# A change to a kernel

A Trainium2 kernel in raw Bass. Each change is traced through the code before it is run; then its result is given, and at the end why.

## The inputs

From the reference program:

~~~python
D_MODEL = 1024
BATCH = 1
SEQ = 256
DEPTH = 1
CONV_W = D_MODEL
CONV_K = 3
M_HEADS = 8
M_V = D_MODEL
M_DV = M_V // M_HEADS
M_DK = M_DV // 2
M_QK = M_HEADS * M_DK
QK_CONV_K = 4
CHUNK = 64
P_HEADS = 8
N_KEYS = 128
N_EXPERTS = N_KEYS * N_KEYS
P_TOPK = 16
P_DQ = 256
P_DKH = P_DQ // 2
P_BLOCK = 128
EPS = 1e-6
_IN_SIZES = (CONV_W, CONV_W, CONV_W, M_QK, M_QK, M_V, M_V, M_HEADS, M_HEADS, D_MODEL, D_MODEL)
IN_WIDTH = sum(_IN_SIZES)
SPLIT_IDX = tuple(int(s) for s in np.cumsum(_IN_SIZES)[:-1])
HEAD_DIM = 64
N_ATTN_HEADS = 8
ATTN_WIDTH = N_ATTN_HEADS * HEAD_DIM
LRU_WIDTH = D_MODEL - ATTN_WIDTH
N_LRU_BLOCKS = 8
LRU_BLOCK = LRU_WIDTH // N_LRU_BLOCKS
MIX_WIDTH = ATTN_WIDTH + LRU_WIDTH
IN_WIDTH_2 = 3 * ATTN_WIDTH + 2 * LRU_WIDTH
CONV_WIDTH = 4
LRU_C = 8.0
D_FF = 4 * D_MODEL
BLOCK_Q = 128
_drawn_inputs = setup_inputs
def setup_inputs(seed=0):
    out = dict(first_inputs(seed))
    for name, value in second_inputs(seed + 1).items():
        if name != "x":
            out[name + "_2"] = value
    return out
def setup_inputs(seed=0):
    import zlib
    import numpy as np
    out = dict(_drawn_inputs(seed))
    spreads = {}
    factors = {'norm1_pre': 2.814,
     'norm1_post': 3.609,
     'b_igate': 64.0,
     'mh_norm_w': 6.229,
     'norm2_post': 8.0,
     'norm1_g_2': 4.39,
     'conv_b_2': 6.39,
     'b_rg_2': 37.788,
     'b_ig_2': 31.492,
     'q_norm_g_2': 8.0,
     'k_norm_g_2': 8.0,
     'norm2_g_2': 9.342}
    for name, (base, spread) in spreads.items():
        noise = np.random.default_rng([zlib.crc32(name.encode()), seed]).standard_normal(out[name].shape)
        drawn = base * np.exp(spread * noise) if base else spread * noise
        out[name] = __import__('jax').numpy.asarray(drawn.astype(out[name].dtype))
    for name, factor in factors.items():
        out[name] = (out[name] * factor).astype(out[name].dtype)
    return out
~~~

## The kernel

This version passes the check below. Parts that the changes do not touch are left out, as marked.

~~~python
import numpy as np
import concourse.bass as bass
from concourse import mybir
from contextlib import ExitStack
f32 = mybir.dt.float32
bf16 = mybir.dt.bfloat16
f32r = mybir.dt.float32r
u32 = mybir.dt.uint32
ALU = mybir.AluOpType
AF = mybir.ActivationFunctionType
AX = mybir.AxisListType
EPS = 1e-6
NEG = -1.0e30
LOWEST = -3.4e38
T, D = 256, 1024
NS = 5
NB = 3
NG = 11
NGB = 8
H2 = [slice(0, 512), slice(512, 1024)]
class Own:
# ... lines 22 to 25 left out
    def inc(self, s=None, value=None):
        s = self.order if s is None else s
        self.counts[s.name] = self.counts.get(s.name, 0) + 1
        assert value is None or value == self.counts[s.name], (s.name, value, self.counts[s.name])
        self.now = (s, self.counts[s.name])
        return s, 1
# ... lines 32 to 35 left out
def plan_loads():
# ... lines 37 to 62 left out
    for nm, key, c0 in rest:
        plan(nm, key, 0, c0, 8, "cols")
# ... lines 65 to 81 left out
    at = {(name[0], 2 * name[1] + c): n for n, (name, i, c, kind) in enumerate(chunks)}
    behind = {chunks[at[place] + 2][1]: step for step, place in enumerate(ADA_AT)}
    moved, ordered = {}, []
    for i, load in enumerate(loads):
# ... lines 86 to 92 left out
def lay_out(inputs):
    packed = np.empty((len(LOADS), 128, 2048), np.float32)
    for i, (_, key, r0, c0, blocks, cols) in enumerate(LOADS):
# ... lines 96 to 99 left out
    rows_uv = np.concatenate([np.asarray(inputs["peer_u"][0]), np.asarray(inputs["peer_v"][0])], axis=1)
    return {"weights": packed, "w_if": np.ascontiguousarray(w_if), "peer_uv": rows_uv}
def build_program(nc, A, out):
    ctx = ExitStack()
    def sem(name):
        return ctx.enter_context(nc.semaphore(name))
    def sb(name, shape, dt=f32):
        return ctx.enter_context(nc.sbuf_tensor(name, shape, dt))
    loads, chunks = LOADS, CHUNKS
    load_at = {o[0]: i for i, o in enumerate(loads)}
    chunk_at = {}
    for n, (name, i, c, kind) in enumerate(chunks):
# ... lines 112 to 118 stand in the diff
        "x", "params0", "params1", "gate_bias", "w_if", "block_diag", "norm_bcast", "norms2", "out")]
    s_chunk, s_tr, s_ada0, s_adaR, s_gate, s_mlb, s_mlqk, s_mlo, s_score, s_comb, s_lgt, s_cum, s_val, s_lrug, s_first = [
        sem("s_" + n) for n in ("chunk", "transposed", "ada0_mm", "ada_mm", "gates_mm", "ml_bcast", "ml_qk", "ml_out",
                                "score_mm", "combine", "logits", "cums", "values", "lru_gates", "first_half")]
    (s_act, s_hi, s_fhi, s_nsq, s_nsd, s_cs, s_h, s_pad, s_silu, s_gx, s_v, s_mlw, s_hm, s_c, s_sig, s_sgm, s_sk, s_q,
     s_sct, s_ex, s_gelu, s_dg, s_lamx, s_v2, s_xl, s_rgt, s_w1, s_a2s, s_glg, s_relu, s_k0, s_xn) = [sem("s_" + n) for n in (
# ... lines 125 to 127 left out
    (s_vec, s_lov, s_flv, s_pc, s_acc, s_var, s_nrm, s_S1, s_hv, s_conv, s_gpre, s_gr, s_cols, s_mlW, s_mlS, s_den,
     s_accR, s_adab, s_u, s_ya, s_m1, s_mix, s_x1, s_y1, s_ei, s_dot, s_wgt, s_lamv, s_lam, s_qkt, s_xlc, s_qk2,
     s_idb, s_clip, s_spl, s_la, s_a2, s_lin, s_gl, s_lrum, s_gsq, s_xo, s_nmax, s_nbr, s_h2s, s_hu, s_rd, s_ei8) = [sem("s_" + n) for n in (
        "vec", "lo_vec", "feat_lo", "params", "ada0_acc", "var", "normed", "S1", "h_vec", "conv", "gate_pre",
        "gate_rows", "gate_cols", "ml_W", "ml_S", "den", "ada_acc", "ada_bc", "u", "ya", "m1", "mix", "x1", "y1n",
        "ei", "dot", "wgt", "lam_v", "lam", "qk_t", "xl_conv", "qkT2", "ident_b", "logit_clip", "softplus", "log_a",
        "a2", "lru_in", "gl", "lru_mul", "g_sq", "xo", "neg_max", "norm_bcast_read", "h2_done", "h_gained", "rstd_diag", "first_experts")]
    s_pool, s_flp, s_id, s_const, s_wbd, s_iu = [sem("s_" + n) for n in (
        "pool", "mix_lo", "ident", "consts", "wbd0", "iu")]
    def counted(*steps):
        at = {}
        for name, n in steps:
            for i in range(n):
                at[name, i] = len(at) + 1
        return at
    TR = counted(("p0", 1), ("x", 4), ("gates", 1), ("p1", 1), ("hm", 8), ("sk", 2), ("h2", 2), ("skb", 2), ("h2b", 2), ("h3", 4), ("qk2", 4),
                 ("h4", 4))
    FHI = counted(("h", 4), ("wif", 1), ("ya", 8), ("ym", 8), ("mix", 8), ("h2", 4), ("h3", 4), ("val_a", 4),
                  ("lru", 2), ("val_b", 4), ("h4", 4), ("g", 32))
    FLV = counted(("h", 4), ("h2", 4), ("h3", 4), ("val", 8), ("h4", 4))
    FLP = counted(("wif", 1), ("ya", 8), ("ym", 8), ("mix", 8), ("lru", 2), ("g", 32))
    NORM = counted(("x", 2), ("hm", 1), ("y1", 2), ("h2", 2), ("y2a", 1), ("h3a", 1), ("y2b", 1), ("h3b", 1), ("q2", 2),
                   ("k2", 2), ("h4", 2))
    SQ = counted(("x", 2), ("y1", 4), ("h2", 4), ("y2a", 2), ("h3a", 2), ("y2b", 2), ("h3b", 2), ("q2", 2), ("k2", 2),
                 ("h4", 4))
    NORM |= {(m, a): NORM[m + "ab"[a], 0] for m in ("y2", "h3") for a in range(2)}
    SQ |= {(m, 2 * a + j): SQ[m + "ab"[a], j] for m in ("y2", "h3") for a in range(2) for j in range(2)}
    TR |= {(m, 2 + i): TR[m + "b", i] for m in ("sk", "h2") for i in range(2)}
    for table in (TR, FHI, FLV):
        table |= {("h4", 2 * a + g): table["h4", 0] + 2 * g + a for g in (1, 0) for a in (1, 0)}
    FIRST = counted(("wo1", 1), ("q", 2), ("y2", 1), ("wp", 1))
# ... lines 159 to 176 stand in the diff
        return s_ring[SLOT[i]], 16 * SLOT[:i + 1].count(SLOT[i])
    ring = [sb(f"ring{i}", [128, 2048]) for i in range(NS)]
    whi = [sb(f"whi{i}", [128, 1024], f32r) for i in range(NB)]
    wlo = [sb(f"wlo{i}", [128, 1024], f32r) for i in range(NB)]
    xs = sb("xs", [128, 2, D])
    bc0 = sb("bc0", [128, D])
# ... lines 183 to 190 stand in the diff
    cs = sb("cs", [128, 8])
    sm = sb("sm", [128, 160])
    gb = sb("gb", [8, 2])
    tri = sb("tri", [128, 2, 128])
    warm = sb("warm", [128, 2])
    iota16 = sb("iota16", [128, 16])
    mneg = sb("mneg", [128, 128], bf16)
    identb = sb("identb", [128, 128], bf16)
    banks = [ctx.enter_context(nc.psum_tensor(f"bank{i}", [128, 512], f32)) for i in range(8)]
    stage = ExitStack()
    def st(name, shape, dt=f32):
        return stage.enter_context(nc.sbuf_tensor(name, shape, dt))
# ... lines 203 to 211 left out
    xn = st("xn", [128, 2, D])
    gates = st("gates", [8, 4, T])
    ones8 = st("ones8", [8, T])
    scr = st("scr", [128, 1664])
    accd = st("accd", [128, 2, 1024])
    nb = st("nb", [128, D])
# ... lines 218 to 223 stand in the diff
    hfh = feats.enter_context(nc.sbuf_tensor("hfh", [128, 8, T], f32r))
    hfl = feats.enter_context(nc.sbuf_tensor("hfl", [128, 8, T], f32r))
    h2t = st("h2t", [128, 2, D])
    qT = st("qT", [128, 2, T])
# ... lines 228 to 230 left out
    rx = st("rx", [128, 3, 40])
    pku = st("pku", [128, 64], u32)
    ei = st("ei", [128, 2, 128], u32)
# ... lines 234 to 239 stand in the diff
    mxl = st("mxl", [128, 8, T], f32r)
    qk_t = st("qk_t", [128, 2, 2, 512])
    v2 = st("v2", [128, 2, 512])
# ... lines 243 to 261 left out
    bc = [bc0[:, :], bcs[:, 1, :], bcs[:, 0, :], bcs[:, 2, :]]
# ... lines 263 to 281 left out
    P0 = [(0, rows(A["c"][0])), (8, rows(A["b_ada"][0])), (56, rows(A["norm1_pre"][0])),
          (64, A["conv_a_w"][0].rearrange("j (r p) -> (j r) p", p=128)),
          (88, A["conv_qk_w"][0].rearrange("j (r p) -> (j r) p", p=128))]
    P1 = [(0, rows(A["norm1_post"][0])), (8, rows(A["mh_norm_w"][0])), (16, rows(A["norm2_pre"][0])),
          (24, rows(A["norm2_post"][0])), (32, rows(A["norm1_g_2"][0])),
          (40, A["conv_w_2"][0].rearrange("j (r p) -> (j r) p", p=128)), (56, rows(A["conv_b_2"][0])),
          (60, rows(A["b_rg_2"][0])), (64, rows(A["b_ig_2"][0])), (68, rows(A["lru_lambda_2"][0])),
          (72, rows(A["norm2_g_2"][0]))]
# ... lines 290 to 300 stand in the diff
        if kind == "cols":
            v = s[:, :, 128 * c:128 * c + 128]
        elif kind == "rows":
            v = s[:, 2 * c:2 * c + 2, :]
        elif kind == "wide":
            v = s[:, :, 512 * c:512 * c + 512]
        else:
            v = s[:, c:c + 1, :]
        hi = whi[n % NB][:, :].rearrange("p (a b) -> p a b", a=v.shape[1])
        lo = wlo[n % NB][:, :].rearrange("p (a b) -> p a b", a=v.shape[1])
# ... lines 311 to 317 stand in the diff
        o = Own(s_chunk)
        frees = [()] * 8
        def bank(b):
# ... lines 321 to 323 left out
        def transposes(pb, srcs, n, *mark):
            for i, src in enumerate(srcs):
                r = e.transpose(pb[:, n * i:n * i + n], src, ident[0:src.shape[0], 0:src.shape[0]])
            r.then_inc(*o.inc(s_tr, TR[mark]))
        def split_done(n):
            e.wait_ge(s_hi, n + 1)
            e.wait_ge(s_lov, n + 1)
# ... lines 331 to 334 left out
        def product(name, f, b, xh, xl_, by_k=None):
# ... lines 336 to 343 left out
            e.wait_ge(s_lov, n + 1)
# ... lines 345 to 347 left out
        def part(n, k0, two, xh, xl_, start, stop, by_k=None, first=None, between=None):
# ... lines 349 to 356 left out
            def lows(a):
                e.wait_ge(s_lov, n + 1)
# ... lines 359 to 363 left out
            if first:
                lows(0).then_inc(*o.inc(s_first, first))
# ... lines 366 to 376 left out
        def scaled_features(a, src, pb, g, mark, shifted=False):
# ... lines 378 to 386 left out
        transposes(banks[7], [rows0[0:120, :]], 120, "p0", 0)
# ... lines 388 to 437 left out
        pb = bank(7)
# ... lines 439 to 447 left out
        transposes(bank(6), [rows1[0:82, :]], 82, "p1", 0)
# ... lines 449 to 476 left out
        def ada_sum(sec):
            e.wait_ge(s_accR, 4 * sec + 4)
            for half in range(2):
# ... lines 480 to 482 left out
                frees[6 + half] = ((s_adab, 2 * sec + half + 1),)
# ... lines 484 to 525 left out
        for f in range(8):
            product("wm", f, f % 4, yh, yl, None if f else ym_ready)
            frees[f % 4] = ((s_mix, f + 1),)
# ... lines 529 to 534 left out
        token_product("wo1", 0, 1, hh, hl, first=FIRST["wo1", 0])
        for i, b in enumerate((4, 5, 0, 1)):
# ... lines 537 to 539 left out
        def keys(g):
            transposes(bank(2 + g % 2), [slot(n_sk)[:, 4 * g + f, :] for f in range(4)], 128, "sk", g)
            frees[2 + g % 2] = ((s_sk, g + 1),)
        keys(0)
# ... lines 544 to 550 stand in the diff
            pb = bank(3)
            e.wait_ge(s_q, Q_DONE[h, 1])
            half_scores(h, 0, pb, 0)
            half_scores(h, 1, pb, 256).then_inc(*o.inc(s_score, SC_DONE[h, 1]))
            frees[3] = ((s_sct, SC_DONE[h, 1]),)
        def twice(v):
            return v.unsqueeze(1).to_broadcast([128, 2, 128])
        def query(g):
            product("wq", g, g % 3, hfh, hfl)
            frees[g % 3] = ((s_q, g + 3),)
        def shifts(two):
            e.wait_ge(s_adab, 4)
            for g in range(2):
                pb = bank(two[g])
                for i in range(4):
                    k = 4 * g + i
                    e.matmul(pb[:, 128 * i:128 * i + 128], bcs[:, 1, 128 * k:128 * k + 128], ident[:, :], start=i == 0,
                             stop=False, skip_group_check=True)
        def features(a, two):
            for g in range(2):
                e.wait_ge(s_hu, 2 * a + g + 1)
                e.wait_ge(s_rd, a + 1)
                scaled_features(a, h2t[:, a, :], banks[two[g]], g, "h2", True)
                frees[two[g]] = ((s_flv, FLV["h2", 2 * a + g]),)
        def first_scores(c, b):
            pb = bank(b)
            e.wait_ge(s_sk, 1)
            e.wait_ge(s_q, 1 + c)
            e.matmul(pb[:, 0:128], qT[:, c, 0:128], skT[:, c, :], start=True, stop=True).then_inc(*o.inc(s_score, 1 + c))
            frees[b] = ((s_sct, 1 + c),)
# ... lines 581 to 587 left out
        for c in range(2):
            hi, lo = split_done(WQ0 + c)
            q = bank(c)[:, 0:256].rearrange("p (r t) -> p r t", r=2)
            for k in range(8):
                e.wait_ge(s_fhi, FHI["h2", k // 4])
                e.wait_ge(s_flv, FLV["h2", k // 4])
# ... lines 594 to 599 left out
            r.then_inc(*o.inc(s_first, FIRST["q", c]))
            frees[c] = ((s_q, 1 + c),)
# ... lines 602 to 604 left out
        for f in range(2):
            e.wait_ge(s_fhi, FHI["h2", 3])
            e.wait_ge(s_flv, FLV["h2", 3])
            query(f)
        pb = bank(2)
        e.wait_ge(s_q, Q_DONE[0, 1])
        half_scores(0, 1, pb, 0).then_inc(*o.inc(s_score, SC_DONE[0, 1]))
        frees[2] = ((s_sct, SC_DONE[0, 1]),)
# ... lines 613 to 618 stand in the diff
                pb = bank(two[g])
                e.wait_ge(s_hu, 4 + 2 * a + g + 1)
                e.wait_ge(s_rd, 2 + a + 1)
                scaled_features(a, h2t[:, a, :], pb, g, "h3")
                frees[two[g]] = ((s_flv, FLV["h3", 2 * a + g]),)
        for n, (a, h) in enumerate(ITS):
            for k in range(16):
                i = 16 * n + k
                e.wait_ge(s_dg, i + 1)
                for j in range(2):
                    r = e.matmul(acc[a][j][:, :], dg[:, i % 4, :], expert_rows(i)[:, 1024 + 512 * j:1536 + 512 * j],
                                 start=h == 0 and k == 0, stop=h == 7 and k == 15)
# ... lines 631 to 641 stand in the diff
                frees[4 + 2 * a + j] = ((s_y1, 5 + 2 * a + j), (s_nsq, SQ["y2", 2 * a + j]))
        two = [bank(0), bank(1)]
        cs_ = []
        def q2_half(a, i0, i1):
            for g in range(2):
                e.wait_ge(s_fhi, FHI["h3", 2 * a + g])
                e.wait_ge(s_flv, FLV["h3", 2 * a + g])
# ... lines 649 to 693 left out
        def weights(g):
# ... lines 695 to 731 left out
        weights(0)
# ... lines 733 to 735 left out
        def tokens_columns(a, g):
            pb = bank(4 + 2 * a + g)
            e.wait_ge(s_hu, 8 + 2 * g + a + 1)
# ... lines 739 to 755 left out
        weights(1)
# ... lines 757 to 762 left out
        wp_part("wpx", 3, FIRST["wp", 0], lambda: tokens_columns(1, 0))
# ... lines 764 to 766 left out
        def up_rows(f, g):
# ... lines 768 to 776 left out
            e.wait_ge(s_lov, n + 1)
# ... lines 778 to 791 left out
        for g in range(32):
# ... lines 793 to 795 left out
            for a in range(2):
                l_h, l_l = gh[:, g, 128 * a:128 * a + 128], gl_[:, g, 128 * a:128 * a + 128]
                for c in range(2):
# ... lines 799 to 803 left out
                    if g == 31:
                        r.then_inc(*o.inc(s_comb, 257 + 2 * a + c))
            if g < 31:
                r.then_inc(*o.inc(s_chunk, chunk_at["dn", g] + 1))
    def scalar_program(e):
        o = Own(s_act)
        def hi(n):
            i, v, h, _ = chunk_of(n)
            e.wait_ge(*arrived(i))
            if n >= NB:
                e.wait_ge(s_chunk, n - NB + 1)
            e.activation(h, v, AF.Copy).then_inc(*o.inc(s_hi, n + 1))
# ... lines 816 to 820 left out
        def load_sqrt():
            e.wait_ge(s_id, 1)
            e.wait_ge(*o.now)
            e.activation(warm[:, 1:2], warm[:, 0:1], AF.Sqrt).then_inc(*o.inc())
# ... lines 825 to 833 left out
        def features_hi(a, g, pb, mark):
            e.wait_ge(s_tr, TR[mark, 2 * a + g])
            e.activation(hfh[:, 4 * g:4 * g + 4, 128 * a:128 * a + 128], pb[:, :].rearrange("p (k t) -> p k t", k=4),
                         AF.Copy).then_inc(*o.inc(s_fhi, FHI[mark, 2 * a + g]))
# ... lines 838 to 840 left out
        def ada_first(j):
# ... lines 842 to 844 left out
            for i in range(2):
                e.activation(accd[:, j % 2, 256 * i:256 * i + 256], slot(j)[:, i, :], AF.Copy, scale=cs[:, i:i + 1]).then_inc(
# ... lines 847 to 851 left out
        for a in range(2):
            e.activation(xn[:, a, :], xs[:, a, :], AF.Square, accum_out=sm[:, a:a + 1]).then_inc(
# ... lines 854 to 857 left out
        for a in range(2):
            e.wait_ge(s_nrm, a + 1)
            e.activation(xn[:, a, :], xs[:, a, :], AF.Copy, scale=sm[:, 2 + a:3 + a]).then_inc(*o.inc(s_xn, a + 1))
# ... lines 861 to 870 left out
        for g in range(4):
# ... lines 872 to 874 left out
            e.activation(hh[:, 2 * g:2 * g + 2, :], cg[:, 2 * g:2 * g + 2, :], AF.Copy).then_inc(
# ... lines 876 to 880 left out
        e.activation(yh[:, :, 0:16], wif[:, :, :], AF.Copy).then_inc(*o.inc(s_fhi, FHI["wif", 0]))
        for g in range(8):
            taken("qk"[g // 4], g % 4)
            e.activation(pad[:, g, 3:259], banks[g % 4][:, 0:256], AF.Copy).then_inc(*o.inc(s_pad, g + 1))
# ... lines 885 to 893 left out
        for j in range(2):
            for i in range(4):
                taken(f"v{j}", i)
            for a in range(2):
                e.activation(vx[:, a, 4 * j:4 * j + 4, 0:128], head_heads(banks[4 - 4 * j + a]), AF.Copy).then_inc(
# ... lines 899 to 905 left out
        def mlstm_out(h):
            e.wait_ge(s_den, h + 1)
            for a in range(2):
                r, num = dn[:, 8 * a + h:8 * a + h + 1], banks[6][:, 129 * a:129 * a + 128]
                e.activation(hm[:, 8 * a + h, :], num, AF.Copy, scale=r).then_inc(*o.inc())
# ... lines 911 to 913 left out
        for f in range(8):
# ... lines 915 to 917 left out
            e.activation(cg[:, f, :], banks[f % 4][:, 0:256], AF.Copy).then_inc(*o.inc(s_c, f + 1))
# ... lines 919 to 925 left out
        for g in range(8):
# ... lines 927 to 929 left out
            e.activation(yh[:, g, :], ya[:, g, :], AF.Copy).then_inc(*o.inc(s_fhi, FHI["ya", g]))
# ... lines 931 to 940 left out
        for h in range(8):
# ... lines 942 to 945 left out
            e.activation(yh[:, h, :], ya[:, h, :], AF.Copy).then_inc(*o.inc(s_fhi, FHI["ym", h]))
# ... lines 947 to 950 left out
        load_sqrt()
        for f in range(8):
            for m in ahead(chunk_at["wm", f]):
                hi(m)
            e.wait_ge(s_mix, f + 1)
            e.activation(hh[:, f, :], mix[:, f, :], AF.Copy).then_inc(*o.inc(s_fhi, FHI["mix", f]))
# ... lines 957 to 959 left out
        e.wait_ge(s_mix, 8)
        for a in range(2):
            square(h2t[:, a, H2[0]], banks[4 + a][:, :], ys[a][0], "y1", a)
# ... lines 963 to 965 left out
        def output_square(a):
            square(h2t[:, a, H2[1]], banks[a][:, :], ys[a][1], "y1", 2 + a)
            root(ys[a], "y1", a)
        def tokens_square(a):
            for j in range(2):
                e.wait_ge(s_x1, 2 * a + j + 1)
                square(jks[a][:, H2[j]], xs[:, a, H2[j]], hs[a][j], "h2", 2 * a + j)
        def keys(g):
            e.wait_ge(s_tr, TR["sk", g])
            e.activation(skT[:, 4 * g:4 * g + 4, :], banks[2 + g % 2][:, :].rearrange("p (a b) -> p a b", a=4),
                         AF.Copy).then_inc(*o.inc(s_sk, g + 1))
        def first_scores(c):
            e.wait_ge(s_score, c + 1)
            e.activation(sct[:, 0, c, :], banks[2 + c][:, 0:128], AF.Copy).then_inc(*o.inc(s_sct, c + 1))
        def first_query(a, c):
            s_ = slice(128 * a, 128 * a + 128)
            e.wait_ge(s_chunk, WQ0 + c + 1) if a else e.wait_ge(s_first, FIRST["q", c])
            e.activation(qT[:, c, s_], banks[c][:, s_], AF.Copy).then_inc(*o.inc(s_q, 2 * a + c + 1))
# ... lines 984 to 988 left out
        e.wait_ge(s_first, FIRST["wo1", 0])
        output_square(0)
        e.wait_ge(s_chunk, WQ0)
        output_square(1)
        tokens_square(0)
        root(hs[0], "h2", 0)
        keys(0)
        keys(1)
        hi(WQ0 + 2)
        for g in range(2):
            features_hi(0, g, banks[(6, 7)[g]], "h2")
# ... lines 1000 to 1003 left out
        root(hs[1], "h2", 1)
# ... lines 1005 to 1007 left out
        for g in range(2):
            features_hi(1, g, banks[(4, 5)[g]], "h2")
# ... lines 1010 to 1017 left out
        hi(WQ0 + 3)
        first_query(1, 1)
        e.wait_ge(s_score, SC_DONE[0, 1])
        e.activation(sct[:, 0, 2:4, :], banks[2][:, 0:256].rearrange("p (a b) -> p a b", a=2), AF.Copy).then_inc(
            *o.inc(s_sct, SC_DONE[0, 1]))
        def scores(h):
            if h >= 2:
                e.wait_ge(s_ei, 2 * h - 2)
            e.wait_ge(s_score, SC_DONE[h, 1])
            e.activation(sct[:, h % 2, :, :], banks[3][:, :].rearrange("p (a b) -> p a b", a=4), AF.Copy).then_inc(
# ... lines 1028 to 1035 stand in the diff
            if n >= 2 and c == 0:
                e.wait_ge(s_dg, 16 * n - 16)
            e.activation(za[:, n % 2, 16 + c:20 + c], za[:, n % 2, c:c + 4], AF.Gelu_apprx_tanh).then_inc(
                *o.inc(s_gelu, g + 1))
        def diagonal(i):
            if i % 4 == 0 or i > LAST:
                e.wait_ge(s_wgt, i // 4 + 1 if i < LAST else LAST // 4 + i - LAST + 1)
            if i >= 4:
                e.wait_ge(s_comb, i - 3)
            e.activation(dg[:, i % 4, :], ident[:, :], AF.Copy,
                         scale=za[:, i // 16 % 2, 16 + i % 16:17 + i % 16]).then_inc(*o.inc(s_dg, i + 1))
        def last_gelu(i):
            e.wait_ge(s_dot, i + 1)
            c = i - 240
            e.activation(za[:, 1, 16 + c:17 + c], za[:, 1, c:c + 1], AF.Gelu_apprx_tanh).then_inc(
                *o.inc(s_gelu, LAST // 4 + i - LAST + 1))
        def load_gelu():
            e.wait_ge(*o.now)
            e.activation(warm[:, 1:2], warm[:, 0:1], AF.Gelu_apprx_tanh).then_inc(*o.inc())
# ... lines 1055 to 1061 stand in the diff
            for j in range(2):
# ... lines 1063 to 1073 stand in the diff
                if g == LAST // 4:
                    break
                gelu(g)
                for i in range(4 * g, 4 * g + 4):
# ... lines 1078 to 1101 stand in the diff
        for g in range(2):
            features_hi(1, g, banks[2 + g], "h3")
        for m in range(3):
            hi(WQ0 + 19 + m)
        for wi, nm in enumerate(("q2", "k2")):
# ... lines 1107 to 1109 left out
            e.wait_ge(s_chunk, chunk_at[nm, 3] + 1)
            for a in range(2):
                if wi:
                    e.wait_ge(s_qkt, a + 1)
                e.activation(sqb[:, 512 * a:512 * a + 512], banks[2 * wi + a][:, :], AF.Square).then_inc(
                    *o.inc(s_nsq, SQ[nm, a]))
                sqrt(s8[:, 16 * wi + 8 * a:16 * wi + 8 * a + 8], nm, a)
        for i in range(4):
            taken("v2", i)
        for a in range(2):
            e.activation(v2[:, a, :], banks[6 + a][:, :], AF.Copy).then_inc(*o.inc(s_v2, a + 1))
        for f in range(4):
            taken("xl", f)
            e.activation(xlp[:, f, 3:259], banks[f % 2][:, 0:256], AF.Copy).then_inc(*o.inc(s_xl, f + 1))
# ... lines 1124 to 1143 left out
        def weights(g):
# ... lines 1145 to 1147 left out
        def values(g):
            for h in range(4 * g, 4 * g + 4):
                r0 = 64 * (h % 2)
                e.wait_ge(s_val, h + 1)
                e.activation(mxh[r0:r0 + 64, h // 2, :], banks[VAL_BANK[h]][r0:r0 + 64, 0:256], AF.Copy).then_inc(
# ... lines 1153 to 1157 left out
        weights(0)
# ... lines 1159 to 1164 left out
        for i in range(2):
            e.wait_ge(s_lrum, i + 1)
            e.activation(mxh[:, 4 + 2 * i:6 + 2 * i, :], tmp[:, 2 * i:2 * i + 2, :], AF.Copy).then_inc(
# ... lines 1168 to 1172 left out
        weights(1)
# ... lines 1174 to 1177 left out
        def tokens_square(j):
            for a in range(2):
                e.wait_ge(s_gsq, 2 * j + a + 1)
                square(sqb[:, 512 * a:512 * a + 512], xs[:, a, H2[j]], hs[a][j], "h4", 2 * j + a)
        tokens_square(0)
        for a in range(2):
            features_hi(a, 0, banks[4 + 2 * a], "h4")
        hi(chunk_at["up", 0] + 1)
        for a in range(2):
            features_hi(a, 1, banks[5 + 2 * a], "h4")
        tokens_square(1)
        for g in range(32):
# ... lines 1190 to 1194 left out
            e.activation(gh[:, g, :], rl[:, g % 3, :], AF.Copy).then_inc(*o.inc(s_fhi, FHI["g", g]))
# ... lines 1196 to 1198 left out
    def vector_program(e):
        o = Own(s_vec)
        def lo(n):
            _, v, h, l = chunk_of(n)
            e.wait_ge(s_hi, n + 1)
            e.tensor_tensor(l, v, h.bitcast(f32), ALU.subtract).then_inc(*o.inc(s_lov, n + 1))
# ... lines 1205 to 1209 left out
        def var(r, ssq, count, *mark):
            e.tensor_scalar(r, ssq, 1.0 / count, EPS, ALU.mult, ALU.add).then_inc(*o.inc(s_var, NORM[mark]))
# ... lines 1212 to 1221 left out
        def gained(out, src, gain, s):
            e.tensor_tensor(out, src, gain, ALU.mult).then_inc(*o.inc(s))
        def add_normed(a, j, z):
            e.scalar_tensor_tensor(out=xs[:, a, H2[j]], in0=z, scalar=ys[a][2], in1=xs[:, a, H2[j]], op0=ALU.mult,
# ... lines 1226 to 1228 left out
        def features_lo(a, g, pb, mark):
            s_ = (slice(None), slice(4 * g, 4 * g + 4), slice(128 * a, 128 * a + 128))
            e.wait_ge(s_fhi, FHI[mark, 2 * a + g])
            e.tensor_tensor(hfl[s_], pb[:, :].rearrange("p (k t) -> p k t", k=4), hfh[s_].bitcast(f32),
                            ALU.subtract).then_inc(*o.inc(s_flv, FLV[mark, 2 * a + g]))
# ... lines 1234 to 1247 left out
        def ada_sum(sec):
            for half in range(2):
# ... lines 1250 to 1253 left out
                if sec == 2:
                    e.scalar_tensor_tensor(out=dst, in0=banks[6 + half][:, :], scalar=1.0, in1=dst, op0=ALU.add,
                                           op1=ALU.add).then_inc(*o.inc(s_adab, m))
                else:
                    e.tensor_tensor(dst, banks[6 + half][:, :], dst, ALU.add).then_inc(*o.inc(s_adab, m))
            if sec != 1:
                e.wait_ge(s_adab, m)
# ... lines 1261 to 1461 left out
        for f in range(8):
# ... lines 1463 to 1466 left out
            e.tensor_tensor(mix[:, f, :], mix[:, f, :], m1[:, f, :], ALU.add).then_inc(*o.inc(s_mix, f + 1))
# ... lines 1468 to 1484 left out
        def output_norm(a):
# ... lines 1486 to 1488 left out
            for j in range(2):
                add_normed(a, j, jks[a][:, H2[j]])
        def tokens_norm(a):
            e.wait_ge(*o.now)
            gained(h2t[:, a, H2[0]], xs[:, a, H2[0]], bcs[:, 0, H2[0]], s_hu)
            root_bias(hs[a], "h2", a, SQ["h2", 2 * a])
            gained(h2t[:, a, H2[1]], xs[:, a, H2[1]], bcs[:, 0, H2[1]], s_hu)
        def tokens_scale(a):
            rstd(hs[a], "h2", a)
            diagonal(a)
        def tokens_done(a):
            for j in range(2):
                e.wait_ge(s_tr, TR["h2", 2 * a + j])
                e.scalar_tensor_tensor(out=h2t[:, a, H2[j]], in0=h2t[:, a, H2[j]], scalar=hs[a][2], in1=bcs[:, 1, H2[j]],
                                       op0=ALU.mult, op1=ALU.add).then_inc(*o.inc(s_h2s))
# ... lines 1504 to 1506 left out
        for g in range(2):
            features_lo(0, g, banks[(6, 7)[g]], "h2")
        output_norm(1)
        tokens_norm(1)
        def route(n):
            a, h = ITS[n]
# ... lines 1513 to 1519 left out
            e.wait_ge(s_sct, SC_DONE[h, a] if n else 1)
            e.wait_ge(*o.now)
            for c in range(2):
                if c and n == 0:
                    e.wait_ge(s_sct, 2)
# ... lines 1525 to 1546 left out
            def decode(k0, k1):
# ... lines 1548 to 1564 left out
                r = e.scalar_tensor_tensor(out=ei[:, a, 16 * h + k0:16 * h + k1], in0=e12[:, k0:k1], scalar=128.0,
# ... lines 1566 to 1584 left out
        def dot(i):
            n, row = i // 16, expert_rows(i)[:, 0:1024]
            if i % 16 == 0:
                e.wait_ge(s_wgt, 4 * n - 4) if n >= 2 else e.wait_ge(s_h2s, 2 * n + 2)
            e.wait_ge(*landed(i))
            e.tensor_tensor_reduce(row, row, h2t[:, ITS[n][0], :], 1.0, 0.0, ALU.mult, ALU.add,
# ... lines 1591 to 1601 left out
        def last_weight(i):
            c = i - 240
            av = za[:, 1, 16 + c:17 + c]
            e.wait_ge(s_gelu, LAST // 4 + i - LAST + 1)
            e.scalar_tensor_tensor(out=av, in0=av, scalar=rx[:, 0, 33:34], in1=rx[:, 0, 16 + c:17 + c], op0=ALU.mult,
                                   op1=ALU.mult).then_inc(*o.inc(s_wgt, LAST // 4 + i - LAST + 1))
        def experts_norm(a):
            for j in range(2):
                e.wait_ge(s_nsq, SQ["y2", 2 * a + j])
                e.wait_ge(*o.now)
                gained(h2t[:, a, H2[j]], banks[4 + 2 * a + j][:, :], bcs[:, 2, H2[j]], s_y1)
                if j == 0:
                    root_bias(ys[a], "y2", a, SQ["y2", 2 * a])
            z = o.now
            yield
            rstd(ys[a], "y2", a)
            e.wait_ge(*z)
            for j in range(2):
# ... lines 1620 to 1630 stand in the diff
            yield
            for g in range(2):
                features_lo(a, g, banks[2 * a + g], "h3")
        def lru_rate():
# ... lines 1635 to 1648 left out
            e.wait_ge(*o.now)
            e.tensor_tensor(l3, l3, l0, ALU.add).then_inc(*o.inc())
            e.wait_ge(*o.now)
            e.tensor_scalar(l3, l3, -8.0, None, ALU.mult).then_inc(*o.inc(s_lam, 1))
# ... lines 1653 to 1663 stand in the diff
            dot(i)
            for _ in range(ROUTE_AT[i]):
# ... lines 1666 to 1674 stand in the diff
            if i == 233:
# ... lines 1676 to 1684 stand in the diff
        for m in range(3):
            lo(WQ0 + 19 + m)
        for wi, nm in enumerate(("q2", "k2")):
            if wi:
                for i in range(4):
                    lo(chunk_at["k2", i] + 2)
            for a in range(2):
                sl = s8[:, 16 * wi + 8 * a:16 * wi + 8 * a + 8]
                e.wait_ge(s_nsq, SQ[nm, a])
# ... lines 1694 to 1696 left out
                var(sl, sl, 64.0, nm, a)
# ... lines 1698 to 1787 left out
        def tokens_done(j):
            for a in range(2):
                if j and a == 0:
                    e.wait_ge(s_first, FIRST["wp", 0])
                else:
                    e.wait_ge(s_chunk, chunk_at["wpx", 2 + j] + 1)
                e.tensor_tensor(xs[:, a, H2[j]], xs[:, a, H2[j]], banks[2 * j + a][:, :], ALU.add).then_inc(
                    *o.inc(s_gsq, 2 * j + a + 1))
                e.wait_ge(*o.now)
                gained(xn3[:, a, H2[j]], xs[:, a, H2[j]], bcs[:, 1, H2[j]], s_hu)
        tokens_done(0)
        lo(chunk_at["up", 0])
        for a in range(2):
            features_lo(a, 0, banks[4 + 2 * a], "h4")
        lo(chunk_at["up", 0] + 1)
        tokens_done(1)
        for a in range(2):
            features_lo(a, 1, banks[5 + 2 * a], "h4")
# ... lines 1806 to 1829 left out
        for a in range(2):
            for c in range(2):
                xo = xs[:, a, 512 * c:512 * c + 512]
                e.wait_ge(s_comb, 257 + 2 * a + c)
                e.scalar_tensor_tensor(out=xo, in0=banks[4 + 2 * a + c][:, :], scalar=hs[a][2], in1=xo, op0=ALU.mult,
                                       op1=ALU.add).then_inc(*o.inc(s_xo, 2 * a + c + 1))
    def gpsimd_program(e):
# ... lines 1837 to 1861 left out
        e.dma_start(wif[:, :, :], A["w_if"]).then_inc(s_if, 16)
        e.dma_start(gb[:, 0:1], A["b_igate"].rearrange("a h -> h a")).then_inc(s_gbias, 16)
        e.dma_start(gb[:, 1:2], A["b_fgate"].rearrange("a h -> h a")).then_inc(s_gbias, 16)
        for r0, src in P1:
            e.dma_start(rows1[r0:r0 + src.shape[0], :], src).then_inc(s_p1, 16)
        for i, nm in enumerate(("q_norm_g_2", "k_norm_g_2")):
            for j in range(2):
                e.dma_start(rows1[80 + i:81 + i, 64 * j:64 * j + 64], A[nm]).then_inc(s_p1, 16)
        e.wait_ge(s_S1, 1)
        for j, c in enumerate((2, 3, 4, 5)):
            e.dma_start(bc[j], A["b_ada"][0][1024 * c:1024 * c + 1024].partition_broadcast(128)).then_inc(s_bc[j], 16)
        e.dma_start(nb[:, :], A["norm1_post"][0].partition_broadcast(128)).then_inc(s_nb, 16)
        for j, nm in enumerate(("norm2_pre", "norm2_post")):
            e.wait_ge(s_nbr, 1 + j)
            e.dma_start(nb[:, :], A[nm][0].partition_broadcast(128)).then_inc(s_nb, 16)
# ... lines 1877 to 1891 stand in the diff
        e.memset(wbd[:, :, :], 0.0).then_inc(*o.inc(s_wbd, 1))
        e.wait_ge(s_wbd, 1)
        for i, nm in enumerate(("w_rg_2", "w_ig_2")):
            for c in range(2):
                src = A[nm][0].rearrange("(m o) c d -> o c m d", o=2)[c]
                e.dma_start(wbd[64 * c:64 * c + 64, 4 * i:4 * i + 4, 64 * c:64 * c + 64], src).then_inc(s_bd, 16)
        e.memset(xlp[:, :, 0:3], 0.0).then_inc(*o.inc(s_wbd, 2))
    def sync_program(e):
        last_chunk = {i: n for n, (_, i, _, _) in enumerate(chunks)}
        def released(i):
            name = loads[i][0]
            if name[0] == "adc":
                j = name[1]
                e.wait_ge(s_ada0, name[1] + 1)
            elif name[0] == "ada":
                e.wait_ge(s_accR, 4 * name[1] + name[2] + 1)
            elif name[0] == "sk":
                e.wait_ge(s_tr, TR["sk", 3])
            else:
                e.wait_ge(s_lov, last_chunk[i] + 1)
        for r0, src in P0:
            e.dma_start(rows0[r0:r0 + src.shape[0], :], src).then_inc(s_p0, 16)
        for i in range(8):
            e.dma_start(places[i], A["weights"][i]).then_inc(s_ring[i], 16)
            if i == 1:
# ... lines 1917 to 1931 stand in the diff
                e.dma_start(out[0][128 * a:128 * a + 128, 512 * c:512 * c + 512],
                            xs[:, a, 512 * c:512 * c + 512]).then_inc(s_out, 16)
        e.wait_ge(s_out, 64)
# ... lines 1935 to 1941 left out
_INS = ["x", "c", "b_ada", "norm1_pre", "norm1_post", "conv_a_w", "conv_qk_w", "b_igate", "b_fgate", "mh_norm_w",
        "norm2_pre", "norm2_post", "norm1_g_2", "conv_w_2", "conv_b_2", "w_rg_2", "b_rg_2", "w_ig_2",
        "b_ig_2", "lru_lambda_2", "q_norm_g_2", "k_norm_g_2", "norm2_g_2"]
# ... lines 1945 to 1957 left out
~~~

## The check

Each version is built for the chip and then run in the instruction-level simulator with its race detector on. The run must end, and the outputs must be finite and agree with the reference within bounds. A version can fail by a data race, a semaphore race, a deadlock, NaN or inf, wrong values, a read of memory that it has not written, or a refusal by the build. The simulator fills memory that was never written with NaN and refuses most reads of bytes that still belong to an earlier tile. The race detector takes semaphore waits and drains, with what follows from them, as order. Queue order serves between TensorE's matmuls and transposes, except in the row-tile case below; on another engine it does not order a compute instruction's write after an earlier compute instruction's read, whatever the distance. It also counts as data races, when nothing orders them, two engines on one PSUM bank and 32-partition quadrant, reads included; two matmuls from different row tiles of one tiling mode into one bank and quadrant; and two Pool instructions in which different Q7 cores both read or both write the same 16 partitions, the cores being counted from each operand's start partition. A wait on an engine's compute instruction covers its earlier compute instructions. Most reads of SBUF or PSUM bytes last written under another tensor's name are refused, padding included.

## Change 1, to the kernel above

~~~diff
--- before.py
+++ after.py
@@ -112,7 +112,7 @@
         chunk_at[(name[0], 2 * name[1] + c)] = n
     WQ0 = chunk_at["wq", 0]
     NCH = len(chunks)
-    s_ring = [sem(f"s_ring{i}") for i in range(NS)] + [sem(f"s_early{i}") for i in range(3)]
+    s_ring = [sem(f"s_ring{i}") for i in range(NS)] + [sem(f"s_early{i}") for i in range(7)]
     s_gath = [sem(f"s_gather{i}") for i in range(NG)]
     s_bc = [sem(f"s_bc{i}") for i in range(4)]
     s_x, s_p0, s_p1, s_gbias, s_if, s_bd, s_nb, s_n2, s_out = [sem("s_" + n) for n in (
@@ -159,18 +159,24 @@
     W1 = counted(("exp", 1), ("ln", 1), ("w", 4), ("exp1", 1), ("ln1", 1), ("w1", 4))
     W1 |= {("exp", 1): W1["exp1", 0], ("ln", 1): W1["ln1", 0]} | {("w", 4 + h): W1["w1", h] for h in range(4)}
     VAL_BANK = [2, 3, 2, 3, 4, 5, 6, 7]
-    ROUTE_AT = [2 if 4 <= i < 16 else int(i >= 16 and i % 16 < 12 and i // 16 + 2 < 16) for i in range(256)]
-    EXP_AFTER = {1: 1, 3: 2} | {4 * n + 1: n + 2 for n in range(1, 14)}
+    ROUTE_AT = [0 if i < 4 else 2 if i < 10 else int(i < 22 or i % 16 >= 6 or i % 16 < 2) for i in range(226)] + [0] * 30
+    EXP_AFTER = {2: 1, 4: 2} | {4 * n + 3: n + 2 for n in range(1, 14)}
+    QUERY_AT = {3: (6, 7), 7: (8,), 11: (9,)} | {16 * n + 3: (8 + n,) for n in range(2, 8)}
+    SCORE_AT = {16 * n + 7: (n + 3) // 2 for n in range(1, 10, 2)} | {16 * 10 + 7: 7}
+    ROUND = (0, 1, 2, 3, 9, 4, 5, 6, 7, 10, 8)
+    ROW_SLOT = [i if i < 9 else ROUND[(i - 9) % NG] for i in range(256)]
+    ROW_BEFORE = [max((j for j in range(i) if ROW_SLOT[j] == ROW_SLOT[i]), default=None) for i in range(256)]
     def landed(i):
-        return s_gath[i % NG], 16 * (i // NG + 1)
+        return s_gath[ROW_SLOT[i]], 16 * ROW_SLOT[:i + 1].count(ROW_SLOT[i])
     Q_DONE = {(0, 0): 2, (0, 1): 4} | {(h, a): 2 * h + 4 for h in range(1, 8) for a in range(2)}
     SC_DONE = {(0, 0): 2, (0, 1): 3} | {(h, a): h + 3 for h in range(1, 8) for a in range(2)}
-    LAST = 244
-    NORM_AT = (244, 245, 246, 248, 251)
+    LAST = 248
+    NORM_AT = (229, 231, 233, 235, 241)
     I_WQ, I_Q2 = load_at["wq", 0], load_at["q2", 0]
     A0, A1 = I_WQ % NS, (I_WQ + 1) % NS
     UV_SLOTS = [(I_WQ + 2 + j) % NS for j in range(3)]
-    SLOT = [i if i < 8 else i % NS if i < I_WQ else (A0, A1)[(i - I_WQ) % 2] if i < I_Q2 else (I_WQ + i - I_Q2) % NS
+    WQ_SLOT = (A0, 8, 9, 10, 11, A1, A0, A1)
+    SLOT = [i if i < 8 else i % NS if i < I_WQ else WQ_SLOT[i - I_WQ] if i < I_Q2 else (I_WQ + i - I_Q2) % NS
             for i in range(len(loads))]
     BEFORE = [max((j for j in range(i) if SLOT[j] == SLOT[i]), default=None) for i in range(len(loads))]
     def arrived(i):
@@ -183,8 +189,6 @@
     bcs = sb("bcs", [128, 3, D])
     ident = sb("ident", [128, 128])
     masks = sb("masks", [128, 384])
-    rows0 = sb("rows0", [128, 128])
-    rows1 = sb("rows1", [128, 128])
     pc0 = sb("pc0", [128, 120])
     pc1 = sb("pc1", [128, 82])
     ada = sb("ada", [128, 16])
@@ -218,6 +222,8 @@
     sgt = st("sgt", [128, 2, T])
     wif = st("wif", [128, 8, 16])
     sel = st("sel", [8, 8, 128])
+    rows0 = st("rows0", [128, 128])
+    rows1 = st("rows1", [128, 128])
     ones_f = st("ones_f", [128, 128])
     stage.close()
     feats = ExitStack()
@@ -234,6 +240,7 @@
     za = st("za", [128, 2, 32])
     dg = st("dg", [128, 4, 128])
     gbuf = st("gbuf", [128, NGB, 2048])
+    g3 = st("g3", [128, D])
     stage.close()
     xn3 = feats.enter_context(nc.sbuf_tensor("xn3", [128, 2, D], f32))
     mxh = st("mxh", [128, 8, T], f32r)
@@ -290,11 +297,15 @@
     G = [gates[:, i, :] for i in range(4)]
     ADA_PE = (7, 7, 7, 7, 7, 7, 6, 6)
     places = [r[:, :] for r in ring] + [t[:, :, :].rearrange("p a b -> p (a b)") for t in (ya, qkT, cg)]
+    places += [gbuf[:, j, :] for j in range(4, 8)]
+    row_places = [gbuf[:, j, :] for j in range(4)] + [ring[j][:, :] for j in UV_SLOTS] + [gbuf[:, j, :] for j in range(4, 8)]
+    qTs = [q.rearrange("p (c t) -> p c t", c=2) for q in (bc0[:, 0:512], bc0[:, 512:1024], bcs[:, 0, 0:512], bcs[:, 0, 512:1024],
+                                                         bcs[:, 1, 0:512])]
+    qTs = [qT] + qTs[0:4] + [qT, qTs[4], qT]
     def slot(i):
         return places[SLOT[i]].rearrange("p (k c) -> p k c", k=loads[i][4])
     def expert_rows(i):
-        j = i % NG
-        return gbuf[:, j, :] if j < NGB else ring[UV_SLOTS[j - NGB]][:, :]
+        return row_places[ROW_SLOT[i]]
     def chunk_of(n):
         name, i, c, kind = chunks[n]
         s = slot(i)
@@ -311,7 +322,7 @@
         return i, v, hi, lo
     def ahead(n):
         return [n + 2] if 0 < n < WQ0 or WQ0 + 16 <= n < NCH - 2 else []
-    ITS = [(n % 2, n // 2) for n in range(16)]
+    ITS = [(n % 2, n // 2) for n in range(12)] + [(0, 6), (0, 7), (1, 6), (1, 7)]
     def head_heads(pb):
         return pb[:, :].rearrange("p (h c) -> p h c", h=4)
     def tensor_program(e):
@@ -544,7 +555,7 @@
         keys(1)
         def half_scores(h, a, pb, at):
             for c in range(2):
-                r = e.matmul(pb[:, at + 128 * c:at + 128 * c + 128], qT[:, c, 128 * a:128 * a + 128],
+                r = e.matmul(pb[:, at + 128 * c:at + 128 * c + 128], qTs[h][:, c, 128 * a:128 * a + 128],
                              skT[:, 2 * h + c, :], start=True, stop=True)
             return r
         def scores(h):
@@ -613,6 +624,8 @@
         query(2)
         query(3)
         scores(1)
+        query(4)
+        query(5)
         acc = [[bank(4 + 2 * a + j) for j in range(2)] for a in range(2)]
         def block_features(a, two):
             for g in range(2):
@@ -631,11 +644,11 @@
                     if i == 255 and j == 0:
                         r.then_inc(*o.inc(s_first, FIRST["y2", 0]))
                 r.then_inc(*o.inc(s_comb, i + 1))
-                if k == 3 and n < 12:
-                    query(4 + n)
-                if k == 7 and n < 12 and n % 2:
-                    scores(2 + n // 2)
-                if i == 248:
+                for g in QUERY_AT.get(i, ()):
+                    query(g)
+                if i in SCORE_AT:
+                    scores(SCORE_AT[i])
+                if i == 235:
                     block_features(0, (0, 1))
         for a in range(2):
             for j in range(2):
@@ -1028,8 +1041,13 @@
                 *o.inc(s_sct, SC_DONE[h, 1]))
         def query(g):
             e.wait_ge(s_chunk, WQ0 + g + 1)
-            e.wait_ge(s_score, SC_DONE[g // 2 - 1, 1])
-            e.activation(qT[:, g % 2, :], banks[g % 3][:, 0:256], AF.Copy).then_inc(*o.inc(s_q, g + 3))
+            if g // 2 in (5, 7):
+                e.wait_ge(s_score, SC_DONE[{5: 0, 7: 5}[g // 2], 1])
+            elif g // 2 == 6:
+                e.wait_ge(s_h2s, 4)
+            else:
+                e.wait_ge(s_hu, 4)
+            e.activation(qTs[g // 2][:, g % 2, :], banks[g % 3][:, 0:256], AF.Copy).then_inc(*o.inc(s_q, g + 3))
         def gelu(g):
             n, c = g // 4, 4 * (g % 4)
             e.wait_ge(s_dot, 4 * g + 4)
@@ -1055,7 +1073,7 @@
         def experts_square(a):
             e.wait_ge(s_ei, 16)
             for j in range(2):
-                e.wait_ge(s_comb, 240) if a == 0 else e.wait_ge(s_first, FIRST["y2", 0]) if j == 0 else e.wait_ge(s_comb, 256)
+                e.wait_ge(s_comb, 224) if a == 0 else e.wait_ge(s_first, FIRST["y2", 0]) if j == 0 else e.wait_ge(s_comb, 256)
                 square(junks[j], banks[4 + 2 * a + j][:, :], ys[a][j], "y2", 2 * a + j)
             root(ys[a], "y2", a)
         def block_square(a):
@@ -1063,11 +1081,16 @@
                 e.wait_ge(s_x1, 4 + 2 * a + j + 1)
                 square(junks[j], xs[:, a, H2[j]], hs[a][j], "h3", 2 * a + j)
             root(hs[a], "h3", a)
+        hi(WQ0 + 4)
         query(2)
+        hi(WQ0 + 5)
         query(3)
+        hi(WQ0 + 6)
         scores(1)
         for n in range(16):
-            if n < 15:
+            if 1 <= n < 7:
+                hi(WQ0 + 9 + n)
+            elif 12 <= n < 15:
                 hi(WQ0 + 4 + n)
             for q in range(4):
                 g = 4 * n + q
@@ -1078,24 +1101,26 @@
                     diagonal(i)
                 if g in EXP_AFTER:
                     route_exp(EXP_AFTER[g])
-                if q == 1 and n < 12:
-                    query(4 + n)
-                if q == 2 and n < 12 and n % 2:
-                    scores(2 + n // 2)
-                if g == 60:
+                if g == 0:
+                    for c in (4, 5):
+                        query(c)
+                        hi(WQ0 + c + 3)
+                for c in QUERY_AT.get(4 * g + 3, ()):
+                    query(c)
+                    if c == 6:
+                        hi(WQ0 + 9)
+                if 4 * g + 3 in SCORE_AT:
+                    scores(SCORE_AT[4 * g + 3])
+                if g in (56, 57):
                     load_sqrt()
-                    experts_square(0)
+                    experts_square(0) if g == 56 else block_square(0)
                     load_gelu()
+                if g == 59:
+                    for f in range(2):
+                        features_hi(0, f, banks[f], "h3")
         for i in range(LAST, 256):
             last_gelu(i)
             diagonal(i)
-            if i == 244:
-                load_sqrt()
-                block_square(0)
-                load_gelu()
-            if i == 249:
-                for g in range(2):
-                    features_hi(0, g, banks[g], "h3")
         load_sqrt()
         experts_square(1)
         block_square(1)
@@ -1620,11 +1645,11 @@
                 add_normed(a, j, h2t[:, a, H2[j]])
             x = o.now
             yield
-            e.wait_ge(s_n2, 32)
+            e.wait_ge(s_n2, 16)
             e.wait_ge(*x)
-            gained(h2t[:, a, H2[0]], xs[:, a, H2[0]], bcs[:, 0, H2[0]], s_hu)
+            gained(h2t[:, a, H2[0]], xs[:, a, H2[0]], g3[:, H2[0]], s_hu)
             root_bias(hs[a], "h3", a, SQ["h3", 2 * a])
-            gained(h2t[:, a, H2[1]], xs[:, a, H2[1]], bcs[:, 0, H2[1]], s_hu)
+            gained(h2t[:, a, H2[1]], xs[:, a, H2[1]], g3[:, H2[1]], s_hu)
             yield
             rstd(hs[a], "h3", a)
             diagonal(a)
@@ -1653,11 +1678,12 @@
         for i, _ in enumerate(route(0)):
             if i == 1:
                 tokens_scale(1)
-        lo(WQ0 + 2)
-        for g in range(2):
-            features_lo(1, g, banks[(4, 5)[g]], "h2")
-        for a in range(2):
-            tokens_done(a)
+            if i == 9:
+                for g in range(2):
+                    features_lo(1, g, banks[(4, 5)[g]], "h2")
+                lo(WQ0 + 2)
+        lo(WQ0 + 3)
+        tokens_done(0)
         norm0 = experts_norm(0)
         rt, n_rt = route(1), 1
         for i in range(256):
@@ -1666,9 +1692,13 @@
                 if next(rt, rt) is rt and n_rt < 15:
                     n_rt += 1
                     rt = route(n_rt)
-            if i == 1:
-                lo(WQ0 + 3)
-            if i % 16 == 4 and i < 240:
+            if i in (1, 3, 4, 6, 8, 10):
+                lo(WQ0 + {1: 4, 3: 5, 4: 6, 6: 7, 8: 8, 10: 9}[i])
+            if i == 9:
+                tokens_done(1)
+            if i % 16 == 4 and 1 <= i // 16 < 7:
+                lo(WQ0 + 9 + i // 16)
+            elif i % 16 == 4 and 12 <= i // 16 < 15:
                 lo(WQ0 + 4 + i // 16)
             if i < LAST and i % 4 == 3:
                 weight(i // 4)
@@ -1676,9 +1706,7 @@
                 lru_rate()
             if i in NORM_AT:
                 next(norm0, None)
-            if LAST < i <= 252:
-                last_weight(i - 1)
-            if i >= 252:
+            if i >= LAST:
                 last_weight(i)
         for _ in experts_norm(1):
             pass
@@ -1877,15 +1905,17 @@
         for i in range(256):
             n = i // 16
             e.wait_ge(s_ei8, 1) if i < 8 else e.wait_ge(s_ei, n + 1)
-            if i >= NG:
-                e.wait_ge(s_comb, i - NG + 1)
-            elif i == NGB:
+            if ROW_BEFORE[i] is not None:
+                e.wait_ge(s_comb, ROW_BEFORE[i] + 1)
+            elif ROW_SLOT[i] == 4:
                 e.wait_ge(s_tr, TR["sk", 3])
+            elif ROW_SLOT[i] >= 7:
+                e.wait_ge(s_lov, WQ0 + 2 * (ROW_SLOT[i] - 6) + 2)
             a, h = ITS[n]
             at = 16 * h + i % 16
             e.indirect_dma_start(
                 out=expert_rows(i), out_offset=None, in_=A["peer_uv"],
-                in_offset=bass.IndirectOffsetOnAxis(ap=ei[:, a, at:at + 1], axis=0)).then_inc(s_gath[i % NG], 16)
+                in_offset=bass.IndirectOffsetOnAxis(ap=ei[:, a, at:at + 1], axis=0)).then_inc(s_gath[ROW_SLOT[i]], 16)
         e.wait_ge(s_comb, 256)
         e.wait_ge(s_flv, FLV["h3", 3])
         e.wait_ge(s_fhi, FHI["h3", 3])
@@ -1917,15 +1947,20 @@
                 for a in range(2):
                     e.dma_start(xs[:, a, :], A["x"][0][128 * a:128 * a + 128, :]).then_inc(s_x, 16)
         for i in range(8, len(loads)):
-            if i == I_WQ + 2:
-                e.wait_ge(s_h2s, 4)
-                for j, nm in enumerate(("norm1_g_2", "norm2_g_2")):
-                    e.dma_start(bcs[:, j, :], A[nm][0].partition_broadcast(128)).then_inc(s_n2, 16)
-            released(BEFORE[i])
+            if i == I_WQ + 5:
+                e.dma_start(g3[:, :], A["norm1_g_2"][0].partition_broadcast(128)).then_inc(s_n2, 16)
+            if i == I_Q2 + 5:
+                e.wait_ge(s_sct, SC_DONE[6, 1])
+                e.dma_start(bcs[:, 1, :], A["norm2_g_2"][0].partition_broadcast(128)).then_inc(s_n2, 16)
+            if BEFORE[i] is not None:
+                released(BEFORE[i])
+            else:
+                e.wait_ge(s_mix, 8)
+                e.wait_ge(s_adab, 8)
             if I_Q2 + 2 <= i < I_Q2 + 5:
-                last = max(r for r in range(256) if r % NG == NGB + UV_SLOTS.index(SLOT[i]))
+                last = max(r for r in range(256) if ROW_SLOT[r] == 4 + UV_SLOTS.index(SLOT[i]))
                 e.wait_ge(s_comb, last + 1)
-            e.dma_start(ring[SLOT[i]][:, :], A["weights"][i]).then_inc(s_ring[SLOT[i]], 16)
+            e.dma_start(places[SLOT[i]], A["weights"][i]).then_inc(s_ring[SLOT[i]], 16)
         for a in range(2):
             for c in range(2):
                 e.wait_ge(s_xo, 2 * a + c + 1)
~~~

### Trace

1. The diff in order.
 - s_ring grows by four semaphores.
 - ROUTE_AT, EXP_AFTER, QUERY_AT, SCORE_AT, ROW_SLOT, LAST=248, NORM_AT and WQ_SLOT are new tables.
 - rows0/rows1 move into the first stage, and g3 (4 KiB) is added after gbuf.
 - places gains gbuf 4..7, row_places is new, and qTs puts heads into bc0, bcs 0 and bcs 1.
 - ITS reorders its last four blocks.
 - TensorE: half_scores reads qTs. Queries 4, 5 come before the row loop, the others go by QUERY_AT, scores by SCORE_AT, and block_features(0) sits at i=235.
 - ScalarE: query() has new waits, hi() calls move, and the squares move to g=56, 57.
 - VectorE: g3 replaces bcs 0, s_n2 is waited at 16, and lo() and tokens_done move.
 - Pool: gather slots and waits change.
 - Sync: the norm loads split, and first uses of slots 8..11 wait on s_mix and s_adab.

2. Slots. 12 ring semaphores match 5+3+4 places. wq loads 1..4 use slots 8..11, which are row slots 7..10. A first gather into row slot 7 waits `s_lov` WQ0+4, that is chunks 2 and 3 of load 1; slot 10 waits WQ0+10, chunks 8 and 9. lo(n) follows hi(n), so both readers are finished. Closed by `WQ0 + 2 * (ROW_SLOT[i] - 6) + 2`.

3. Row rotation. Rows 0..8 take slots 0..8. Rows 9..19 take 0,1,2,3,9,4,5,6,7,10,8. Row 20 takes slot 0 after row 9 and waits s_comb 10. Row 13 (slot 9) needs lo(WQ0+7), issued at i=6; row 18 needs lo(WQ0+9), issued at i=10. Each comes before the dot that needs it. The last rows of slots 4, 5, 6 are 245, 246, 247.

4. First use of gbuf by weight loads. Sync waits `s_mix` 8 and `s_adab` 8. Which first-stage tensors lie below is in omitted lines, so neither a fault nor its absence can be drawn from it. The same holds for the total space.

5. Routes. The old table gave 24+13*12=180 steps for 15 routes, 12 each. The new one gives 12 in i=4..9, 12 in 10..21, then 12 per 16 rows; route 15 ends at i=225. Route k ends at 16(k-1)+1 for k>=3, ahead of dot(16k). The exp of route 2 used to follow weight(3), which came after that route's last step, so its result is not consumed inside the route. Moving it to g=4 still precedes weight(8) at i=35.

6. hi/lo order on the wq chunks. Vector runs lo 2, 3, then 4..9 at i=1,3,4,6,8,10, and 10..15 at i=20..100. Scalar runs hi 4, query 2, hi 5, query 3, hi 6, scores 1. After group 0 come query 4, hi 7, query 5, hi 8, query 6, hi 9, query 7. hi(9) needs s_chunk WQ0+7, query 6 on TensorE, whose lo(6) is at vector i=4. Query 7 needs lo(7), i=6. Vector next needs scalar's gelu(1) at i=7, so no cycle arises here.

7. New homes of the query tensors. The right-hand side `qTs[4]` is read while the list has five entries, so it is bcs 1. Heads 0..7 get qT, bc0 lo, bc0 hi, bcs0 lo, bcs0 hi, qT, bcs1 lo, qT. Heads 1..4 wait s_hu 4, after both output_norm and tokens_norm calls, so the printed gain reads of bcs 0 are done. Head 6 waits s_h2s 4, after the vector reads of bcs 1. All are written by ScalarE before TensorE waits s_q.

8. Reuse of qT. Head 5 waits `s_score` SC_DONE[0,1]=3, long met. Head 7 waits SC_DONE[5,1] = 5+3 = 8. When does s_score reach 8? Its values are 1, 2 for first_scores, 3 for the half, 4 for scores(1), then h+3 for each scores(h). So 8 is given only by scores(5).

9. Where scores(5) sits. SCORE_AT has 16n+7 for n=1,3,5,7,9 with heads 2,3,4,5,6: 23:2, 55:3, 87:4, 119:5, 151:6, and 167:7. TensorE issues scores(5) only after the matmuls of row 119, which begin with `e.wait_ge(s_dg, i + 1)`, that is s_dg>=120.

10. Where query(14), the first of head 7, sits. QUERY_AT has 16n+3 with 8+n: 35:10, 51:11, 67:12, 83:13, 99:14, 115:15. On ScalarE the lookup `QUERY_AT.get(4 * g + 3, ())` meets 99 at g=24. By then diagonal(0..99) have been issued, so s_dg is at most 100. query(14) waits s_chunk WQ0+15, which TensorE can give after row 99: hi(WQ0+14) is issued at n=5 and lo at i=84. Then `e.wait_ge(s_score, SC_DONE[{5: 0, 7: 5}[g // 2], 1])` waits s_score>=8.

11. Can TensorE get there? After query(14) it goes to row 100 and waits s_dg 101. That increment is diagonal(100), behind the blocked ScalarE wait. s_score is 7, from scores(4) at row 87. No other printed call gives scores(5): before the loop only scores(1), inside it only SCORE_AT. VectorE soon stops too, in weight(25) waiting for a gelu. The cycle is ScalarE on s_score 8, TensorE on s_dg 101, on every schedule.

12. Does a different position of head 5 rescue it? Its queries 10, 11 are at 35 and 51, so its data are ready, but scores(5) stays at 119. Query 15 at 115 would also be before 119. The cycle stands.

13. Remaining places. sct: scores(7) waits s_ei 12, route 11 done at 161, before 167; heads 6 and 7 hold both slots for blocks 12..15. Block a=0 ends at row 223, matching s_comb 224. LAST=248 gives s_wgt 63 for row 248, matching 62+0+1.

14. s_n2. Vector now waits 16 for g3 at i=233. The norm2_g_2 load into bcs 1 is queued behind loads waiting s_comb 246..248, so it cannot feed that wait. The later read in `gained(xn3[:, a, H2[j]], xs[:, a, H2[j]], bcs[:, 1, H2[j]], s_hu)` shows no wait for 32 in printed lines; lines 1698 to 1787 are left out. The Trainium skill's DMA page says only the full completion count means the data landed, so a data race may stand there. It lies well after row 99.

15. Weighing. The certain fault is step 11, met at row 99/100 whatever the timing. The possible race on bcs 1 would come only after the expert loop, which is never finished. The forecast is that the kernel stops with ScalarE waiting for scores(5), a deadlock.

Verdict before the run: it deadlocks (chance of passing: 3 in 100).

### Result

The version deadlocked.

~~~text
DeadlockException: Deadlock detected!
simulate(): machine quiescent with 54 timeline(s) still parked — deadlock:
  core 0 I-10375: parked on SemWait { wait: SyncWait { sync_type: semaphore, id: 171, ant_name: Some("s_gelu"), wait_mode: sem_ge_imm, wait_value: Some(26), wait_reg: None }, receive_overhead_ns: 7 }
  core 0 I-12389: parked on SemWait { wait: SyncWait { sync_type: semaphore, id: 145, ant_name: Some("s_combine"), wait_mode: sem_ge_imm, wait_value: Some(101), wait_reg: None }, receive_overhead_ns: 8 }
  core 0 I-216: parked on SemWait { wait: SyncWait { sync_type: semaphore, id: 145, ant_name: Some("s_combine"), wait_mode: sem_ge_imm, wait_value: Some(246), wait_reg: None }, receive_overhead_ns: 0 }
[cut]
~~~

## Trying a fix

Step 11 found it: `s_gelu` 26 is VectorE's weight(25), `s_combine` 101 Pool's wait; the message is cut. Queries 14 and 15 must follow row 119's scores(5), because they overwrite head 5's `qT`. Step 14's unguarded `bcs` 1 read likely needs `s_n2` 32.

~~~diff
--- before.py
+++ after.py
@@ -162,5 +162,5 @@
     ROUTE_AT = [0 if i < 4 else 2 if i < 10 else int(i < 22 or i % 16 >= 6 or i % 16 < 2) for i in range(226)] + [0] * 30
     EXP_AFTER = {2: 1, 4: 2} | {4 * n + 3: n + 2 for n in range(1, 14)}
-    QUERY_AT = {3: (6, 7), 7: (8,), 11: (9,)} | {16 * n + 3: (8 + n,) for n in range(2, 8)}
+    QUERY_AT = {3: (6, 7), 7: (8,), 11: (9,)} | {16 * n + 3: (8 + n if n < 6 else 6 + n,) for n in (2, 3, 4, 5, 8, 9)}
     SCORE_AT = {16 * n + 7: (n + 3) // 2 for n in range(1, 10, 2)} | {16 * 10 + 7: 7}
     ROUND = (0, 1, 2, 3, 9, 4, 5, 6, 7, 10, 8)
@@ -1823,4 +1823,5 @@
                     *o.inc(s_gsq, 2 * j + a + 1))
                 e.wait_ge(*o.now)
+                e.wait_ge(s_n2, 32)
                 gained(xn3[:, a, H2[j]], xs[:, a, H2[j]], bcs[:, 1, H2[j]], s_hu)
         tokens_done(0)
~~~

Queries 14 and 15 now stand at rows 131 and 147, after scores(5) at 119 and before scores(7) at 167. The chunk 17 and 18 conversions, which need them, come later still. The norm load is issued before its new wait, since its own waits are met by row 247. The remaining risk is an overlap of `g3`, `gbuf` or `junks` with tensors in left-out lines, which the deadlock may have hidden. Chance of passing: 77 in 100.

The patched version passed the check.

The run confirms that rows 131 and 147 end the deadlock and that nothing hidden fails the check; the patched version was not run on a chip. The move cures it, giving up head 7's early queries. "must follow" holds only while `SCORE_AT` keeps 119 and head 7 keeps `qT`: a home of its own, with the wait for `scores(5)` dropped, would be another remedy (not run). The wait for 32 rested on left-out lines, was not tested alone and may be needless order.

## Why change 1 failed

The deciding rule comes from the code: each engine runs its own stream in order, so a wait there must be met without anything queued behind it. Before the change the wait was for the preceding head, whose scores `k == 7 and n < 12 and n % 2` placed before the next head's first query. The Trainium skill's page on debugging hangs lists unsatisfiable semaphore waits as a cause of hangs, so a chip would hang too (not run).

The trace in hindsight. The forecast was right and reached the real cause. Steps 8 to 11 decided it, and they hold. Step 4 rested on left-out lines about what lies below the new weight slots; the patched version keeps that code, and the check found no fault there. The doubt in step 14 about `bcs[:, 1, H2[j]]` is not settled by this run, because the patched version adds a wait for 32 before that read: a left-out line may already have ordered it. Both runs were in the simulator, so what passed there is not shown for a chip.

To carry over. When a buffer is shared by two uses and the steps are placed by row tables, check that the row releasing the old use comes before the row where an in-order engine waits to overwrite it, if any row up to the releasing one needs work that is queued behind that wait.
